# A change to a kernel

A Trainium2 kernel in raw Bass. Each change is traced through the code before it is run; then its result is given, and at the end why.

## The inputs

From the reference program:

~~~python
D_MODEL = 1024
BATCH = 1
SEQ = 256
DEPTH = 1
CHUNK = 64
HEAD_DIM = 64
N_HEADS_SB = 4
N_HEADS_CH = 8
CONV_CH = 256
CONV_WIDTH = 3
N_PREV_CHUNKS = 8
BAND = (N_PREV_CHUNKS + 1) * CHUNK
REL_CLIP = 128
Q_BLOCK = 128
D_SB = N_HEADS_SB * HEAD_DIM
D_CH = N_HEADS_CH * HEAD_DIM
D_MIX = D_SB + D_CH + CONV_CH
D_IN = 3 * D_SB + 3 * D_CH + 3 * CONV_CH
N_OUT_GROUPS = D_MIX // HEAD_DIM
D_FF = ((8 * D_MODEL // 3 + 255) // 256) * 256
EPS = 1e-6
GMLP_WIDTH = 768
GMLP_GROUPS = 4
GMLP_GROUP_DIM = GMLP_WIDTH // GMLP_GROUPS
GMLP_CHUNK = 128
HEADS_PER_GROUP = 4
DILATED_GROUPS = ((128, 1), (512, 4), (2048, 16))
N_ATTN_GROUPS = 3
N_ATTN_HEADS = N_ATTN_GROUPS * HEADS_PER_GROUP
ATTN_WIDTH = N_ATTN_HEADS * HEAD_DIM
ATTN_OUT_WIDTH = HEADS_PER_GROUP * HEAD_DIM
ATTN_BLOCK = 128
ROPE_THETA = 500000.0
ROT_DIM = HEAD_DIM // 4
N_BRANCHES = 2
IN_WIDTH = 2 * GMLP_WIDTH + 3 * ATTN_WIDTH + N_BRANCHES * D_MODEL
D_FF_2 = 2816
_drawn_inputs = setup_inputs
def setup_inputs(seed=0):
    out = dict(first_inputs(seed))
    for name, value in second_inputs(seed + 1).items():
        if name != "x":
            out[name + "_2"] = value
    return out
def setup_inputs(seed=0):
    import zlib
    import numpy as np
    out = dict(_drawn_inputs(seed))
    spreads = {}
    factors = {'q_norm_w': 4.219,
     'k_norm_w': 5.337,
     'out_norm_w': 3.388,
     'ffn_norm_w': 4.665,
     'mix_norm_g_2': 7.198,
     'gmlp_norm_g_2': 27.676,
     'ffn_norm_g_2': 16.537,
     'conv_b_2': 47.222,
     'final_norm_g_2': 8.111,
     'b_spatial_2': 3.419}
    for name, (base, spread) in spreads.items():
        noise = np.random.default_rng([zlib.crc32(name.encode()), seed]).standard_normal(out[name].shape)
        drawn = base * np.exp(spread * noise) if base else spread * noise
        out[name] = __import__('jax').numpy.asarray(drawn.astype(out[name].dtype))
    for name, factor in factors.items():
        out[name] = (out[name] * factor).astype(out[name].dtype)
    return out
~~~

## The kernel

This version passes the check below. Parts that the changes do not touch are left out, as marked.

~~~python
import concourse.bass as bass
from concourse import mybir
import numpy as np
F32 = mybir.dt.float32
F32R = mybir.dt.float32r
I32 = mybir.dt.int32
ALU = mybir.AluOpType
ACT = mybir.ActivationFunctionType
AX = mybir.AxisListType
D = 1024
FF = 2816
NF = FF // 128
KT = D // 128
EPS = 1e-6
BIG = 1.0e30
HOLD = 4
WARM = 10
UNIT = 1024
XT = 264
GROUPS_1 = [(0, 512), (512, 256), (768, 512), (1280, 512), (1792, 512)]
CONV_COLS = [2560, 2816, 2688, 2944, 2304, 2432]
GROUPS_2 = [(1536, 512), (2048, 256), (2304, 512), (2816, 256), (3072, 512), (3584, 256),
            (768, 512), (1280, 256)]
GATES_AHEAD = 2
GATE_COLS = 3840
V_ON, V_QK, V_CW, V_GG, V_C2, V_CB, V_N = 0, 8, 10, 16, 22, 88, 110
MAGIC = 1.5 * 2.0 ** 23
TWO_PI = 6.283185307179586
TP_HI = round(TWO_PI * 1024) / 1024
TP_LO = TWO_PI - TP_HI
PI_32 = 3.1415925
INV_FREQ = [1.0, 0.1939227432012558, 0.03760603070259094, 0.007292664609849453, 0.0014142135623842478,
            0.00027424818836152554, 5.3182957344688475e-05, 1.0313385246263351e-05]
TURNS = {8: -1.6105975943630455, 16: 2.3772461169130457, 24: -0.8939688666801969}
def split_angle(v):
    hi = round(TURNS[v] * 1024) / 1024
    return hi, TURNS[v] - hi
def ffn_steps():
    steps = [("up", 0)]
    for f in range(NF):
        steps.append(("gu" if f >= 4 else "g", f))
        if 0 <= f - 2 < NF - HOLD:
            steps.append(("dn", f - 2))
    return steps + [("dn", f) for f in range(NF - HOLD, NF)]
def merge_steps():
    steps = [("gate", d) for d in range(GATES_AHEAD)]
    for d in range(KT):
        if d + GATES_AHEAD < KT:
            steps.append(("gate", d + GATES_AHEAD))
        steps.append(("br", d))
        if 0 <= d - HOLD:
            steps.append(("out", d - HOLD))
    return steps + [("out", d) for d in range(KT - HOLD, KT)]
def weight_units():
    units = []
    def tiles(name, c0):
        units.append([(name, k, c0, 128) for k in range(KT)])
    def groups(name, cols):
        for c0, w in cols:
            per = UNIT // w
            for k in range(0, KT, per):
                units.append([(name, k + i, c0, w) for i in range(per)])
    def ffn(gate, up, up0, down):
        for what, f in ffn_steps():
            if what == "up":
                groups(up, [(up0, 512)])
            elif what == "dn":
                units.append([(down, f, 0, D)])
            else:
                tiles(gate, f * 128)
                if what == "gu":
                    tiles(up, up0 + f * 128)
    groups("w_in", GROUPS_1)
    for c0 in CONV_COLS:
# ... lines 75 to 92 left out
class Queue:
    def __init__(self, sem):
        self.sem, self.count, self.ops, self.seen = sem, 0, [], {}
    def wait(self, *tokens):
        for sem, value in tokens:
            if self.seen.get(sem.name, 0) < value:
                self.seen[sem.name] = value
                self.ops.append((None, sem, value))
    def __call__(self, fn, *tokens, inc=True):
        self.wait(*tokens)
        self.ops.append([fn, inc])
        if inc:
            self.count += 1
            return (self.sem, self.count)
    def mark(self):
        if not self.ops[-1][1]:
            self.ops[-1][1] = True
            self.count += 1
        return (self.sem, self.count)
    def dma(self, sem, value, fn, *tokens):
        self.wait(*tokens)
        self.ops.append((fn, sem))
        return (sem, value)
    def play(self, eng):
        for op in self.ops:
            if op[0] is None:
                eng.wait_ge(op[1], op[2])
            elif op[1] is True:
                op[0](eng).then_inc(self.sem, 1)
            elif op[1] is False:
                op[0](eng)
            else:
                op[0](eng).then_inc(op[1], 16)
def two_block_program(nc, T, out):
    units = weight_units()
    NU = len(units)
    NR, NH, LA = 4, 7, 5
    def at(off, name, shape, dt=F32):
        return nc.alloc_sbuf_tensor_at(name, shape, dt, offset=off)
    class Arena:
        def __init__(self, lo, hi=229360):
            self.lo, self.hi = lo, hi
        def __call__(self, name, shape, dt=F32):
            off, n = self.lo, 4
            for s in shape[1:]:
                n *= s
            grain = 512 if n >= 512 else 32
            off = (off + grain - 1) // grain * grain
            self.lo = off + (n + 31) // 32 * 32
            assert self.lo <= self.hi, (name, self.lo, self.hi)
            return at(off, name, shape, dt)
    M = Arena(16512)
    vec = M("vec", [128, V_N])
# ... lines 146 to 150 left out
    pos_i = M("pos_i", [128, 2], I32)
    raw = [M(f"raw{i}", [128, 2 * UNIT]) for i in range(NR)]
    whi = [M(f"whi{i}", [128, UNIT], F32R) for i in range(NH)]
    wlo = [M(f"wlo{i}", [128, UNIT], F32R) for i in range(NH)]
    xres = M("xres", [128, 2, D])
    xa_at = M.lo
    xa_h = M("xa_h", [128, KT, 256], F32R)
    xa_l = M("xa_l", [128, KT, 256], F32R)
    xb_at = M.lo
    xb_h = M("xb_h", [128, KT, 256], F32R)
    xb_l = M("xb_l", [128, KT, 256], F32R)
    xt = at(xb_at, "xt", [128, KT, XT])
    last = at(xa_at, "last", [128, D])
    junk = at(xa_at + 4096, "junk", [128, D])
    xsq = at(M.lo, "xsq", [128, KT, 256])
    gains = [M(f"gain{i}", [128, D]) for i in range(2)]
    ident = M("ident", [128, 128])
# ... lines 168 to 171 left out
    pb = [nc.alloc_psum_tensor(f"bank{i}", [128, 512], F32) for i in range(8)]
    def semaphore(name):
        return nc.alloc_semaphore(f"s_{name}")
    sraw = [semaphore(f"raw{i}") for i in range(NR)]
    P, A, V, G = [Queue(semaphore(n)) for n in ("pe", "act", "dve", "pool")]
    S = Queue(None)
    def mm(o, l, r, start, stop, *w, inc=False):
        return P(lambda e: e.matmul(o, l, r, start=start, stop=stop), *w, inc=inc)
    def mm3(o, lh, ll, rh, rl, first, last, *w):
        mm(o, lh, rh, first, False, *w)
        mm(o, lh, rl, False, False)
        mm(o, ll, rh, False, last)
    def tr(o, i):
        P(lambda e: e.transpose(o, i, ident[:, :]), id_tok, inc=False)
    def act(o, i, f, *w, **kw):
        return A(lambda e: e.activation(o, i, f, **kw), *w)
    def copy(o, i, *w, **kw):
        return act(o, i, ACT.Copy, *w, **kw)
    def vcopy(o, i, *w):
        return V(lambda e: e.tensor_copy(o, i), *w)
    def tt(q, o, a, b, op, *w):
        return q(lambda e: e.tensor_tensor(out=o, in0=a, in1=b, op=op), *w)
    def ts(q, o, a, s1, s2, op0, op1, *w):
        if op1 is None:
            return q(lambda e: e.tensor_scalar(o, a, s1, None, op0=op0), *w)
        return q(lambda e: e.tensor_scalar(o, a, s1, s2, op0=op0, op1=op1), *w)
    def stt(o, a, s, b, op0, op1, *w):
        return V(lambda e: e.scalar_tensor_tensor(out=o, in0=a, scalar=s, in1=b, op0=op0, op1=op1), *w)
    def rsum(o, i, *w):
        return V(lambda e: e.tensor_reduce(o, i, AX.X, ALU.add), *w)
    def reciprocal(o, i, *w):
        return V(lambda e: e.reciprocal(o, i), *w)
    def low(o, src, hi, *w):
        return tt(V, o, src, hi.bitcast(F32), ALU.subtract, *w)
    def low_gain(o, src, gain, hi, *w):
        return stt(o, src, gain, hi.bitcast(F32), ALU.mult, ALU.subtract, *w)
    def memset(o, v, *w):
        return G(lambda e: e.memset(o, v), *w)
    def select(o, pattern, op, fill, base, cm, *w):
        return G(lambda e: e.affine_select(out=o, in_=o, compare_op=op, fill=fill, base=base,
                                           pattern=pattern, channel_multiplier=cm), *w)
    def inv_sqrt(o, i, n, *w):
        return tt(G, o, i, half[:, 0:n], ALU.pow, half_tok, *w)
    def flat(ap):
        return ap.rearrange("p a b -> p (a b)")
    def by64(ap):
        return ap.rearrange("p (g d) -> p g d", d=64)
    def over64(ap):
        return ap.unsqueeze(2).broadcast_to([128, ap.shape[1], 64])
# ... lines 221 to 223 left out
    def load_to(c):
        while weights["load"] <= min(c, NU // 2 - 1):
            n = weights["load"]
            slot = raw[n % NR]
            split_before = [wlo_tok[2 * (n - NR) + 1]] if n >= NR else []
            loads[n % NR] += 1
            tok = S.dma(sraw[n % NR], 16 * loads[n % NR],
                        lambda e, n=n, slot=slot: e.dma_start(slot[:, :], T["w"][n]), *split_before)
            raw_tok[2 * n], raw_tok[2 * n + 1] = tok, tok
            weights["load"] += 1
    def load_half(q, u, i):
        c, o = u // 2, slice(u % 2 * UNIT + i * 512, u % 2 * UNIT + i * 512 + 512)
        raw_tok[u, i] = q.dma(semaphore(f"first{u}{i}"), 16, lambda e: e.dma_start(raw[c][:, o], T["w"][c][:, o]))
        weights["load"] = c + 1
    def load_unit(u):
        c, o = u // 2, slice(u % 2 * UNIT, u % 2 * UNIT + UNIT)
        raw_tok[u] = S.dma(semaphore(f"first{u}"), 16, lambda e: e.dma_start(raw[c][:, o], T["w"][c][:, o]))
        weights["load"] = c + 1
    def split_half(u, i):
        o = slice(i * 512, i * 512 + 512)
        src = raw[u // 2][:, u % 2 * UNIT + i * 512:u % 2 * UNIT + i * 512 + 512]
        h, l = whi[u][:, o], wlo[u][:, o]
        whi_tok[u, i] = copy(h, src, raw_tok[u, i])
        wlo_tok[u, i] = wlo_tok[u] = low(l, src, h, whi_tok[u, i])
        weights["split"] = u + 1
    def split_to(u):
        while weights["split"] <= min(u, NU - 1) and not weights["hold"]:
            n = weights["split"]
            if n >= NH and n - NH not in wfree:
                return
            c = n // 2
            src = raw[c % NR][:, (n % 2) * UNIT:(n % 2 + 1) * UNIT]
            h, l = whi[n % NH][:, :], wlo[n % NH][:, :]
            used_before = [wfree[n - NH]] if n >= NH else []
            whi_tok[n] = copy(h, src, raw_tok[n], *used_before)
            wlo_tok[n] = low(l, src, h, whi_tok[n])
            weights["split"] += 1
            if n % 2 == 1:
                load_to(c + NR)
    def next_units(n):
        weights["unit"] += n
        return list(range(weights["unit"] - n, weights["unit"]))
    def unit(u):
        split_to(u + LA)
        P.wait(wlo_tok[u])
        return whi[u % NH], wlo[u % NH]
    def release(u):
        wfree[u] = P.mark()
        return wfree[u]
    bank_free = {i: [] for i in range(8)}
    def token_unit(u, ts_, xh, xl, banks, ready):
        h, l = unit(u)
        w = units[u][0][3]
        for t in ts_:
            for i, (_, k, _, _) in enumerate(units[u]):
                first = bank_free[banks[t]] if k == 0 else []
                mm3(pb[banks[t]][:, 0:w], xh[:, k, t * 128:t * 128 + 128], xl[:, k, t * 128:t * 128 + 128],
                    h[:, i * w:(i + 1) * w], l[:, i * w:(i + 1) * w], k == 0, k == KT - 1, *first, *ready(k, t))
    def feature_unit(u, bank, c0, t0, t1, xh, xl, ready):
        h, l = unit(u)
        for k in range(KT):
            first = bank_free[bank] if k == 0 else []
            mm3(pb[bank][:, c0:c0 + t1 - t0], h[:, k * 128:k * 128 + 128], l[:, k * 128:k * 128 + 128],
                xh[:, k, t0:t1], xl[:, k, t0:t1], k == 0, k == KT - 1, *first, *ready(k))
    acc_tok = {}
    def out_unit(u, ts_, lh, ll, first, last, *w, halves=(0, 1)):
        h, l = unit(u)
        for t in ts_:
            for hf in halves:
                bank = 4 + 2 * t + hf
                mm3(pb[bank][:, :], lh[:, t * 128:t * 128 + 128], ll[:, t * 128:t * 128 + 128],
                    h[:, hf * 512:hf * 512 + 512], l[:, hf * 512:hf * 512 + 512], first, last,
                    *(bank_free[bank] if first else []), *w)
                if last:
                    acc_tok[t, hf] = P.mark()
    gain_tok, norm_tok = {}, {"x": [], "xn0": [], "xn1": [], "dst": []}
    ld_row = [semaphore(f"row{i}") for i in range(2)]
    rows = [0, 0]
    def load_gain(slot, name, *w):
        rows[slot] += 1
        gain_tok[name] = S.dma(ld_row[slot], 16 * rows[slot], lambda e: e.dma_start(
            gains[slot][:, :], T[name].broadcast_to([128, D])), *w)
    def add_norm(t, slot, name, to):
        sqs = []
        for hf in range(2):
# ... lines 309 to 317 left out
        for hf in range(2):
            c = slice(hf * 512, hf * 512 + 512)
            norm_tok[t, hf] = stt(to[:, c], xres[:, t, c], rstd[:, t:t + 1], gains[slot][:, c], ALU.mult, ALU.mult,
                                  g, gain_tok[name])
    def norm_transposes(t, dh, dl):
        for hf in range(2):
            bank = 2 + hf
# ... lines 325 to 337 left out
        if t == 1:
            weights["hold"] = False
    def held_out(held, slot, name, dst):
        n = len(held)
        for i, (u, lh, ll, w) in enumerate(held):
            weights["hold"] = i >= n - 2
            out_unit(u, (0,), lh, ll, False, i == n - 1, *w)
        add_norm(0, slot, name, xn)
        if dst is None:
            return last_out(held, slot, name)
        for i, (u, lh, ll, w) in enumerate(held):
            if i == n - 1 and dst is not None:
                norm_transposes(0, *dst)
            weights["hold"] = i >= n - 2
            if i < n - 2:
                split_to(u + NH - 1)
            out_unit(u, (1,), lh, ll, False, i == n - 1, *w)
            release(u)
        add_norm(1, slot, name, xn)
    def last_out(held, slot, name):
        sqs = []
        for hf in range(2):
# ... lines 360 to 369 left out
    ld = {n: semaphore(n) for n in ("vec", "x", "bias", "ws", "bb", "pos")}
    xt_tok = []
    def load_xt(k0, k1):
        tok = S.dma(semaphore(f"xt{k0}"), 16, lambda e: e.dma_start(xt[:, k0:k1, :], T["xt"][:, k0:k1, :]))
        xt_tok.extend([tok] * (k1 - k0))
# ... lines 375 to 389 left out
    N = Arena(phase)
# ... lines 391 to 401 left out
    bias = N("bias", [128, 8, 256])
# ... lines 403 to 417 left out
    cva = at(qb_at, "cva", [128, 2, 256])
    cvh = at(qb_at + 2048, "cvh", [128, 2, 256])
    cvy = at(kb_at, "cvy", [128, 2, 256])
# ... lines 421 to 438 left out
    def first_group(w, banks):
        for k in range(KT):
            u, o = k // 2, slice(k % 2 * 512, k % 2 * 512 + 512)
            h, l = whi[u][:, o], wlo[u][:, o]
            parts = ((xa_h, h, (xhi_tok[k], whi_tok[u, k % 2])), (xa_l, h, (xtok[k],)), (xa_h, l, (wlo_tok[u, k % 2],)))
            for i, (x, m, toks) in enumerate(parts):
                for t in range(2):
                    mm(pb[banks[t]][:, :], x[:, k, t * 128:t * 128 + 128], m, k == 0 and i == 0, k == KT - 1 and i == 2, *toks)
            if k % 2 == 1:
                release(u)
                split_to(LA + 1)
    def square_sum(i):
        k = 4 * i
        a = act(xsq[:, k:k + 4, :], xt[:, k:k + 4, 0:256], ACT.Square)
        v = tt(V, xsq[:, k:k + 2, :], xsq[:, k:k + 2, :], xsq[:, k + 2:k + 4, :], ALU.add, a)
        return tt(V, xsq[:, k, :], xsq[:, k, :], xsq[:, k + 1, :], ALU.add, v)
# ... lines 455 to 459 left out
    def rms_1():
        P.wait(*sq_tok, one_tok)
        for t in range(2):
            for i in range(2):
                mm(pb[7][:, t:t + 1], xsq[:, 4 * i, t * 128:t * 128 + 128], ones[:, 0:1], i == 0, i == 1)
        v = ts(V, mean[:, 0:2], pb[7][:, 0:2], 1.0 / D, EPS, ALU.mult, ALU.add, P.mark())
        bank_free[7] = [v]
        return inv_sqrt(rstd[:, 0:2], mean[:, 0:2], 2, v)
# ... lines 468 to 470 left out
        for half_, bank in ((0, 4), (1, 5)):
# ... lines 472 to 500 left out
    def sb_after(b):
        for h in (2 * b, 2 * b + 1):
            _, _, L, gm = wk[4 * (h % 2):4 * (h % 2) + 4]
            bank = 4 + h % 2
            o = pb[bank]
            mm(o[:, 0:256], tri[:, :], L[:, 0:256], True, False, sb["L", h], tri_tok, neg_tok, *bank_free[bank])
            mm(o[:, 128:256], negs[:, :], L[:, 256:384], False, True)
            p = mm(o[:, 256:384], tri[:, :], L[:, 256:384], True, True, inc=True)
            v = tt(V, gm[:, :], o[:, 0:384], gm[:, :], ALU.add, p, sb["g", h])
            bank_free[bank] = [v]
            sb["w", h] = act(gm[:, :], gm[:, :], ACT.Exp, v)
    def sb_out(h):
        gm = wk[4 * (h % 2) + 3]
        c = slice(h * 64, h * 64 + 64)
        o0, o1 = pb[7][:, h * 64:h * 64 + 64], pb[7][:, 256 + h * 64:256 + h * 64 + 64]
        mm(o0, gm[:, 0:128], va[:, 0, c], True, True, sb["w", h], *sb["v"], *bank_free[7])
        mm(o1, gm[:, 128:256], va[:, 0, c], True, False)
        sb["out", h] = [mm(o1, gm[:, 256:384], va[:, 1, c], False, True, inc=True)]
    finishes = [0]
    sq_free, ytok = {0: [], 1: []}, {}
    def finish(bank, kt, ptok, den_col=None, den_tok=None):
        n = finishes[0]
        finishes[0] += 1
        y, s2, m8, r8 = yt[n % 2], sq[n % 2], st[:, n, 0:8], st[:, n, 8:16]
        src, stok = pb[bank][:, :], ptok
        if den_tok is not None:
            stok = tt(V, by64(y[:, :]), by64(src), over64(rden[:, den_col:den_col + 8]), ALU.mult, ptok, den_tok)
            src = y[:, :]
        a = act(s2[:, :], src, ACT.Square, stok, *sq_free[n % 2], scale=0.125)
        v = rsum(m8, by64(s2[:, :]), a)
        sq_free[n % 2] = [v]
        g = ts(G, m8, m8, EPS, None, ALU.add, None, v)
        g = inv_sqrt(r8, m8, 8, g)
        v = []
        def scaled():
            v.append(tt(V, by64(y[:, :]), by64(src), over64(r8), ALU.mult, g, stok))
        def transposed():
            P.wait(*v)
            for b in range(2):
                for t in range(2):
                    c, i = b * 256 + t * 128, t * 256 + b * 128
                    tr(pb[bank][:, c:c + 128], y[:, i:i + 128])
            p = P.mark()
            gn = [vec[:, V_ON + kt + b:V_ON + kt + b + 1] for b in range(2)]
            for b in range(2):
                a = copy(xb_h[:, kt + b, :], pb[bank][:, b * 256:b * 256 + 256], p, scale=gn[b])
            for b in range(2):
                ytok[kt + b] = low_gain(xb_l[:, kt + b, :], pb[bank][:, b * 256:b * 256 + 256], gn[b],
                                        xb_h[:, kt + b, :], a)
            bank_free[bank] = [ytok[kt + 1]]
        return scaled, transposed
    ch = {}
    def head_norm(x, toks, n):
        m, r = hst[:, n, 0, :], hst[:, n, 1, :]
        for t in range(2):
            s2 = sq[t]
            a = act(s2[:, :], x[:, t, :], ACT.Square, toks[t], *sq_free[t], scale=0.125)
            v = rsum(m[:, 8 * t:8 * t + 8], by64(s2[:, :]), a)
            sq_free[t] = [v]
        g = ts(G, m, m, EPS, None, ALU.add, None, v)
        g = inv_sqrt(r, m, 16, g)
        return lambda: [tt(V, by64(x[:, t, :]), by64(x[:, t, :]), over64(r[:, 8 * t:8 * t + 8]), ALU.mult, g)
                        for t in range(2)]
    def ch_transposes(src, dst, toks, what):
        P.wait(*toks)
        for hf in range(2):
# ... lines 567 to 580 left out
        b, p0, bank, s = h // 2, 64 * (h % 2), 4 + h % 2, wk[h % 4]
# ... lines 582 to 585 left out
        for c0, c1, m0, t in ((0, 256, 0, 1), (256, 384, 128, 0)):
# ... lines 587 to 592 left out
        bank_free[bank] = [v]
    def ch_probs(h):
        bank, s, pt = 6 + h % 2, wk[h % 4], wk[4 + h % 4]
        used_before = ch["out", h - 4] if h >= 4 else sb["out", 2] + sb["out", 3]
        P.wait(ch["e", h], *bank_free[bank])
        for i in range(3):
            tr(pb[bank][:, i * 128:i * 128 + 128], s[:, i * 128:i * 128 + 128])
        p = P.mark()
        ch["T", h] = [p]
        ch["pT", h] = copy(pt[:, :], pb[bank][:, 0:384], p, *used_before)
        bank_free[bank] = [ch["pT", h]]
    def ch_out(h):
        bank, pt, c, o = 2 + h // 4, wk[4 + h % 4], slice(h * 64, h * 64 + 64), (h % 4) * 64
        o0, o1 = pb[bank][:, o:o + 64], pb[bank][:, 256 + o:256 + o + 64]
        mm(o1, pt[:, 0:128], vb[:, 0, c], True, False, ch["pT", h], *ch["v"], *bank_free[bank])
        mm(o1, pt[:, 128:256], vb[:, 1, c], False, True)
        ch["out", h] = [mm(o0, pt[:, 256:384], vb[:, 0, c], True, True, inc=True)]
    def ch_finish(g):
        v = V(lambda e: e.reciprocal(rden[:, g * 8:g * 8 + 8], den[:, g * 8:g * 8 + 8]), ch["e", 4 * g + 3])
        return finish(2 + g, 2 + 2 * g, ch["out", 4 * g + 3][0], 8 * g, v)
    cv = {}
    def conv_unit(n):
        bank, c0, ft, u = [0, 0, 1, 1, 0, 0][n], 256 * (n % 2), n // 2, next_units(1)[0]
        feature_unit(u, bank, c0, 0, 256, xa_h, xa_l, lambda k: [])
        p = release(u)
        if n in (1, 3):
            a = copy(cva[:, ft, :], pb[bank][:, 0:256], p)
            v = tt(V, cvh[:, ft, :], pb[bank][:, 256:512], cva[:, ft, :], ALU.mult, a)
            bank_free[bank] = [v]
            v = tt(V, cvh[:, ft, :], cvh[:, ft, :], r2bc[:, :], ALU.mult, v, cv["r2bc"])
            w = [vec[:, V_CW + ft * 3 + j:V_CW + ft * 3 + j + 1] for j in range(3)]
            v = ts(V, cvy[:, ft, :], cvh[:, ft, :], w[2], None, ALU.mult, None, v)
            v = stt(cvy[:, ft, 1:256], cvh[:, ft, 0:255], w[1], cvy[:, ft, 1:256], ALU.mult, ALU.add, v)
            v = stt(cvy[:, ft, 2:256], cvh[:, ft, 0:254], w[0], cvy[:, ft, 2:256], ALU.mult, ALU.add, v)
            cv["y", ft] = tt(V, cvy[:, ft, :], cvy[:, ft, :], rbc[:, :], ALU.mult, v)
        elif n in (4, 5):
            bank_free[bank] = []
            if n == 5:
                for ft in range(2):
                    v = tt(V, cvy[:, ft, :], pb[bank][:, ft * 256:ft * 256 + 256], cvy[:, ft, :], ALU.mult,
                           p, cv["y", ft])
                bank_free[bank] = [v]
                cv["out"] = v
    def rstd_rows():
        v = [ts(V, dgr[:, t, :], ident[:, :], rstd[:, t:t + 1], None, ALU.mult, None, id_tok, *rstd_tok)
             for t in range(2)]
        def rows():
            P.wait(*v, one_tok, *bank_free[7])
            for t in range(2):
                mm(pb[7][:, t * 128:t * 128 + 128], ones[:, :], dgr[:, t, :], True, True)
            a = copy(rbc[:, :], pb[7][:, 0:256], P.mark())
            bank_free[7] = [a]
            cv["r2bc"] = act(r2bc[:, :], rbc[:, :], ACT.Square, a)
        return rows
    def group_1(i, dst):
        w = GROUPS_1[i][1]
        banks = (2 * (i % 2), 2 * (i % 2) + 1)
# ... lines 650 to 751 left out
    us = next_units(KT)
    def mix_1(k):
        return us[k], xb_h[:, k, :], xb_l[:, k, :], [ytok[k]]
    for k in range(KT - HOLD):
# ... lines 756 to 760 left out
        elif k == 1:
            P.wait(cv["out"], *bank_free[1])
            for t in range(2):
                for ft in range(2):
                    c = t * 256 + ft * 128
                    tr(pb[1][:, c:c + 128], cvy[:, ft, t * 128:t * 128 + 128])
            cv_scaled, cv_finish = finish(1, 6, P.mark())
        elif k == 2:
            ch_finish_1()
            cv_scaled()
        elif k == 3:
            cv_finish()
    held_out([mix_1(k) for k in range(KT - HOLD, KT)], 0, "ffn_norm_w", (xa_h, xa_l))
    def ffn(xh, xl, activation, slot, name, dst, between=lambda f: None):
        arena = Arena(phase)
        hh = [arena(f"hh{name}{i}", [128, 256], F32R) for i in range(6)]
        hl = [arena(f"hl{name}{i}", [128, 256], F32R) for i in range(6)]
        hx = [arena(f"hx{name}{i}", [128, 256]) for i in range(2)]
        ga = [arena(f"ga{name}{i}", [128, 256]) for i in range(2)]
        ux = [arena(f"ux{name}{i}", [128, 512]) for i in range(2)]
        uf = arena(f"uf{name}", [128, 4, 256])
        plan = [(what, f, next_units({"up": 4, "gu": 2, "g": 1, "dn": 1}[what])) for what, f in ffn_steps()]
        done, htok, utok = {}, {}, []
        def gated(f, p):
            g, x, h, l, bank = ga[f % 2], hx[f % 2], hh[f % 6][:, :], hl[f % 6][:, :], (f + 2) % 4
            a = activation(f, g, bank, p)
            u = uf[:, f, :] if f < 4 else pb[bank][:, 256:512]
            v = tt(V, x[:, :], u, g[:, :], ALU.mult, a, *(utok if f < 4 else []))
            bank_free[bank] = [v]
            a = copy(h, x[:, :], v, *([done[f - 6]] if f >= 6 else []))
            htok[f] = low(l, x[:, :], h, a)
            between(f)
        def down(f):
            return hh[f % 6], hl[f % 6], [htok[f]]
        def ready(k, t=1):
            return [norm_tok["T", t, k // 4]]
        def up_transposes():
            for i in range(2):
                P.wait(*xtoks, *bank_free[i])
                for f in range(2):
                    for t in range(2):
                        c = f * 256 + t * 128
                        tr(pb[i][:, c:c + 128], ux[t][:, (2 * i + f) * 128:(2 * i + f) * 128 + 128])
                utok.append(copy(flat(uf[:, 2 * i:2 * i + 2, :]), pb[i][:, :], P.mark()))
                bank_free[i] = [utok[i]]
        us, xtoks = plan[0][2], []
        for t in range(2):
            for n, u in enumerate(us):
                if t == 0 and n == 3:
                    norm_transposes(1, xh, xl)
                token_unit(u, (t,), xh, xl, (0, 1), ready)
                if t == 1:
                    p = release(u)
            xtoks.append(copy(ux[t][:, :], pb[t][:, :], P.mark()))
            bank_free[t] = [xtoks[t]]
        for what, f, us in plan[1:]:
            if what == "dn":
                if f < NF - HOLD:
                    lh, ll, w = down(f)
                    out_unit(us[0], (0, 1), lh, ll, f == 0, False, *w)
                    done[f] = release(us[0])
                continue
            bank = (f + 2) % 4
            for j, u in enumerate(us):
                if j == 1:
                    bank_free[bank] = []
                feature_unit(u, bank, 256 * j, 0, 256, xh, xl, ready)
                p = release(u)
            if f == 0:
                up_transposes()
            gated(f, p)
        held_out([(us[0], *down(f)) for what, f, us in plan[-HOLD:]], slot, name, dst)
    def silu(f, g, bank, p):
        return act(g[:, :], pb[bank][:, 0:256], ACT.Silu, p)
    C = Arena(phase + 24 * 1024)
    ws = C("ws", [128, 4, 128])
    bb = C("bb", [128, 6, 128])
    dmask = C("dmask", [128, 3, 256])
    dist_i = C("dist_i", [128, 256], I32)
    dist = C("dist", [128, 256])
# ... lines 841 to 861 left out
    def step(o, a, s1, s2, op0, op1=None, *w):
        return ts(G, o, a, s1, s2, op0, op1, *w, (G.sem, G.count))
    def plus(o, a, b, op=ALU.add):
        return tt(G, o, a, b, op, (G.sem, G.count))
    def nearest(o, a, scale):
        step(o, a, scale, MAGIC, ALU.mult, ALU.add)
        step(o, o, MAGIC, None, ALU.subtract)
    def take(o, a, n, c):
        step(x_, n, -c, None, ALU.mult)
        plus(o, a, x_)
# ... lines 872 to 903 left out
    ang_tok = [step(c_, c_, TWO_PI / 4, None, ALU.add)]
    def sines(f):
        if f == 12:
            a = act(rope[:, :, 0, :].rearrange("p t i -> p i t"), ang[:, 1, :].rearrange("p (i t) -> p i t", t=2),
                    ACT.Sin, *ang_tok)
            rope_tok.append(a)
            a = act(rope[:, :, 1, :].rearrange("p t i -> p i t"), ang[:, 0, :].rearrange("p (i t) -> p i t", t=2),
                    ACT.Sin)
            rope_tok.append(a)
    rope_tok = []
    ffn(xa_h, xa_l, silu, 1, "mix_norm_g_2", (xb_h, xb_l), sines)
    load_gain(1, "final_norm_g_2", norm_tok[1, 0], norm_tok[1, 1])
    qtok = at(xa_at, "qtok", [128, 2, 768])
    ktok = at(xa_at + 6144, "ktok", [128, 2, 768])
    N = Arena(C.lo)
    qt = N("qt", [128, 6, 256])
    kt = N("kt", [128, 6, 256])
    sc = [N(f"sc{i}", [128, 768]) for i in range(2)]
    pt = [N(f"pt{i}", [128, 768]) for i in range(2)]
    K = Arena(C.lo)
    sg = [K(f"sg{i}", [128, 512]) for i in range(4)]
# ... lines 925 to 933 left out
    uT = N2("uT", [128, 6, 256])
# ... lines 935 to 939 left out
    ready_x = lambda k, t: [norm_tok["T", t, k // 4]]
    done = {}
    def group_2(i, dst, c0, func=ACT.Copy):
        w = GROUPS_2[i][1]
        banks = (2 * i % 3, (2 * i + 1) % 3)
        us = next_units(w // 128)
        if i == 0:
            for n, u in enumerate(us):
                if n == 3:
                    norm_transposes(1, xb_h, xb_l)
                token_unit(u, (0,), xb_h, xb_l, banks, ready_x)
        for u in us:
            token_unit(u, (1,) if i == 0 else (0, 1), xb_h, xb_l, banks, ready_x)
            p = release(u)
            if u == us[-1]:
                done[i] = []
                for t in range(2):
                    a = act(dst[:, t, c0:c0 + w], pb[banks[t]][:, 0:w], func, p)
                    bank_free[banks[t]] = [a]
                    done[i].append(a)
            yield
    def rotate(x, toks):
# ... lines 962 to 972 left out
        return r
    def qk_transposes(src, dst, b, bank, toks, scale):
        P.wait(*toks, *bank_free[bank])
        for i in range(2):
            for t in range(2):
                tr(pb[bank][:, i * 256 + t * 128:i * 256 + t * 128 + 128], src[:, t, (b + i) * 128:(b + i) * 128 + 128])
        p = P.mark()
        if scale is not None:
            r = copy(flat(dst[:, b:b + 2, :]), pb[bank][:, :], p, scale=scale)
        else:
            r = vcopy(flat(dst[:, b:b + 2, :]), pb[bank][:, :], p)
        bank_free[bank] = [r]
        return r
    STEPS = [(p, t) for p in range(2) for t in (1, 0)]
    dl = {}
# ... lines 988 to 1002 left out
            def least(o, i, mask, start, res, *w):
                return V(lambda e: e.tensor_tensor_reduce(o, i, mask, 1.0, start, ALU.add, ALU.min, res), *w)
# ... lines 1005 to 1019 left out
    def dl_probs(m):
        t = STEPS[m][1]
        nb = 6 if t else 3
        for i in range(2):
            P.wait(dl["p", m, i])
            for bank, b0, b1 in ((4 + 2 * i, 0, min(nb, 4)), (5 + 2 * i, 4, nb)):
                if b0 >= b1:
# ... lines 1027 to 1036 left out
    def dl_out(m):
        p, t = STEPS[m]
        kts = 2 if t else 1
        for g in range(3):
            for k in range(kts):
                b = g * kts + k
                for i in range(2):
                    c = (4 * g + 2 * p + i) * 64
                    mm(pb[3][64 * i:64 * i + 64, p * 256 + t * 128:p * 256 + t * 128 + 128], vtok[:, k, c:c + 64],
                       pt[i][:, b * 128:b * 128 + 128], b == 0, b == 3 * kts - 1, dl["pT", m, i, 0 if b < 4 else 4],
                       *done[4], *done[5], *(bank_free[3] if m == 0 else []))
        dl["out", m] = [P.mark()]
    def dl_finish():
        o = flat(xa_h[:, 6:8, :])
        a = copy(o, pb[3][:, :], *dl["out", 3])
        branch_tok.append(low(flat(xa_l[:, 6:8, :]), pb[3][:, :], o, a))
        bank_free[3] = [branch_tok[-1]]
    branch_tok = []
    def v_norm():
        for t in range(2):
            junk = flat(uT[:, 3 * t:3 * t + 3, :])
            junk_tok.append(act(junk, zv[:, t, :], ACT.Square, *done[6], *done[7], scale=768.0 ** -0.5,
                            accum_out=vst[:, t:t + 1]))
        g = ts(G, vst[:, 2:4], vst[:, 0:2], EPS, None, ALU.add, None, *junk_tok)
        g = inv_sqrt(vst[:, 4:6], vst[:, 2:4], 2, g)
        return [ts(V, zv[:, t, :], zv[:, t, :], vst[:, 4 + t:5 + t], None, ALU.mult, None, g) for t in range(2)]
    mixed_tok, junk_tok = {}, []
    def token_mix(i, toks):
        bank = 4 + i
# ... lines 1066 to 1076 left out
    def token_gate(i):
        bank, y = 4 + i, yy[i % 2]
        for c in (2 * i, 2 * i + 1):
            o = (c % 2) * 256
            v = stt(y[:, o:o + 256].rearrange("p (t s) -> p t s", t=2),
                    pb[bank][:, o:o + 256].rearrange("p (t s) -> p t s", t=2), vec[:, V_GG + c:V_GG + c + 1],
                    bb[:, c, :].unsqueeze(1).broadcast_to([128, 2, 128]), ALU.mult, ALU.add, mixed_tok[i], bb_tok, *gate_old[i % 2])
        bank_free[bank] = [v]
        v = tt(V, y[:, :], y[:, :], flat(uT[:, 2 * i:2 * i + 2, :]), ALU.mult, v, u_tok[i])
        o = flat(xa_h[:, 2 * i:2 * i + 2, :])
        a = copy(o, y[:, :], v)
        gate_old[i % 2] = [a]
        branch_tok.append(low(flat(xa_l[:, 2 * i:2 * i + 2, :]), y[:, :], o, a))
    gate_old = {0: [], 1: []}
    u_tok = {}
    def u_unit(c):
        bank = (c // 2) % 3
        u = next_units(1)[0]
        if c % 2 == 1:
            bank_free[bank] = []
        feature_unit(u, bank, 256 * (c % 2), 0, 256, xb_h, xb_l, lambda k: ready_x(k, 0) + ready_x(k, 1))
        p = release(u)
        if c % 2 == 1:
            u_tok[c // 2] = act(flat(uT[:, c - 1:c + 1, :]), pb[bank][:, :], ACT.Gelu, p, *junk_tok)
            bank_free[bank] = [u_tok[c // 2]]
    for i, (dst, c0) in enumerate(((qtok, 0), (qtok, 512))):
        for _ in group_2(i, dst, c0):
            pass
    qr = rotate(qtok, done[0] + done[1])
    for n, _ in enumerate(group_2(2, ktok, 0)):
        if n == 2:
            qT_tok = [qk_transposes(qtok, qt, 0, 4, qr, -0.125), qk_transposes(qtok, qt, 2, 5, qr, -0.125)]
# ... lines 1109 to 1148 left out
    u_unit(5)
    token_gate(1)
    token_gate(2)
    held = []
    sg_tok, m_tok, sum_tok = {}, {}, {}
    def merge_gate(d):
        bank = d % 2
        for b, u in enumerate(next_units(2)):
            if b == 1:
                bank_free[bank] = []
            feature_unit(u, bank, 256 * b, 0, 256, xb_h, xb_l, lambda k: [])
            p = release(u)
        sg_tok[d] = act(sg[d % 4][:, :], pb[bank][:, :], ACT.Sigmoid, p, *sum_tok.get(d - 4, []))
        bank_free[bank] = [sg_tok[d]]
    def merge(d):
        bank, u = 2 + d % 2, next_units(1)[0]
        h, l = unit(u)
        P.wait(*branch_tok, *bank_free[bank])
        for k in range(KT):
            c = 0 if k < 6 else 256
            mm3(pb[bank][:, c:c + 256], h[:, k * 128:k * 128 + 128], l[:, k * 128:k * 128 + 128],
                xa_h[:, k, :], xa_l[:, k, :], k in (0, 6), k in (5, 7))
        p = release(u)
        v = tt(V, mt[:, :], pb[bank][:, :], sg[d % 4][:, :], ALU.mult, p, sg_tok[d])
        bank_free[bank] = [v]
        x, h, l = mx[d % 2], mh[d % 6][:, :], ml[d % 6][:, :]
        v = tt(V, x[:, :], mt[:, 0:256], mt[:, 256:512], ALU.add, v)
        sum_tok[d] = [v]
        a = copy(h, x[:, :], v, *out_done.get(d - 6, []))
        m_tok[d] = low(l, x[:, :], h, a)
    out_done = {}
    for what, d in merge_steps():
# ... lines 1181 to 1184 left out
        else:
            u = next_units(1)[0]
            if d < KT - HOLD:
                out_unit(u, (0, 1), mh[d % 6], ml[d % 6], d == 0, False, m_tok[d])
                out_done[d] = [release(u)]
            else:
                held.append((u, mh[d % 6], ml[d % 6], [m_tok[d]]))
    held_out(held, 0, "ffn_norm_g_2", (xb_h, xb_l))
    def conv_gelu(f, g, bank, p):
        w = [vec[:, V_C2 + 3 * f + j:V_C2 + 3 * f + j + 1] for j in range(3)]
        a = act(g[:, :], pb[bank][:, 0:256], ACT.Identity, p, scale=w[2], bias=vec[:, V_CB + f:V_CB + f + 1])
        v = stt(g[:, 1:256], pb[bank][:, 0:255], w[1], g[:, 1:256], ALU.mult, ALU.add, a)
        v = stt(g[:, 2:256], pb[bank][:, 0:254], w[0], g[:, 2:256], ALU.mult, ALU.add, v)
        return act(g[:, :], g[:, :], ACT.Gelu, v)
    ffn(xb_h, xb_l, conv_gelu, 1, "final_norm_g_2", None)
    ends = []
    for t in range(2):
        for hf in range(2):
            c = slice(hf * 512, hf * 512 + 512)
            s = semaphore(f"out{t}{hf}")
            src = (xn if t == 0 else last)[:, c]
            ends.append(S.dma(s, 16, lambda e, src=src, t=t, c=c: e.dma_start(out[:, t, c], src), norm_tok[t, hf]))
    S.wait(*ends)
# ... lines 1208 to 1211 left out
        def _(e):
            S.play(e)
        @block.tensor
        def _(e):
            P.play(e)
        @block.scalar
        def _(e):
            A.play(e)
        @block.vector
        def _(e):
            V.play(e)
        @block.gpsimd
        def _(e):
            G.play(e)
def host_layout(I):
    def tiles(v):
        return v.reshape(-1, 128).T
# ... lines 1229 to 1232 left out
        for name, k, c0, n in pieces:
# ... lines 1234 to 1241 left out
    qk = np.stack([np.tile(I[n][0], 2) for n in ("q_norm_w", "k_norm_w")], axis=1)
# ... lines 1243 to 1245 left out
    vec = np.concatenate([tiles(I["out_norm_w"][0]), qk, taps1,
                          tiles(I["gmlp_norm_g_2"][0]), taps2, tiles(I["conv_b_2"][0])], axis=1)
# ... lines 1248 to 1261 left out
def kernel(**inputs):
# ... lines 1263 to 1267 left out
    for n, a in laid.items():
        a = np.ascontiguousarray(a)
        arrays[f"in_{n}_dram"] = a
        args[n] = nc.dram_tensor(f"in_{n}_dram", a.shape, mybir.dt.from_np(a.dtype), kind="ExternalInput").ap()
    out = nc.dram_tensor("out_0_dram", (128, 2, D), F32, kind="ExternalOutput").ap()
# ... lines 1273 to 1276 left out
~~~

## The check

Each version is built for the chip and then run in the instruction-level simulator with its race detector on. The run must end, and the outputs must be finite and agree with the reference within bounds. A version can fail by a data race, a semaphore race, a deadlock, NaN or inf, wrong values, a read of memory that it has not written, or a refusal by the build. The simulator fills memory that was never written with NaN and refuses most reads of bytes that still belong to an earlier tile.

## Change 1, to the kernel above

~~~diff
--- before.py
+++ after.py
@@ -154,11 +154,11 @@
     wlo = [M(f"wlo{i}", [128, UNIT], F32R) for i in range(NH)]
     xres = M("xres", [128, 2, D])
     xa_at = M.lo
-    xa_h = M("xa_h", [128, KT, 256], F32R)
-    xa_l = M("xa_l", [128, KT, 256], F32R)
+    xa = M("xa", [128, KT, 2, 256], F32R)
+    xa_h, xa_l = xa[:, :, 0, :], xa[:, :, 1, :]
     xb_at = M.lo
-    xb_h = M("xb_h", [128, KT, 256], F32R)
-    xb_l = M("xb_l", [128, KT, 256], F32R)
+    xb = M("xb", [128, KT, 2, 256], F32R)
+    xb_h, xb_l = xb[:, :, 0, :], xb[:, :, 1, :]
     xt = at(xb_at, "xt", [128, KT, XT])
     last = at(xa_at, "last", [128, D])
     junk = at(xa_at + 4096, "junk", [128, D])
@@ -263,8 +263,17 @@
     def next_units(n):
         weights["unit"] += n
         return list(range(weights["unit"] - n, weights["unit"]))
+    pending = []
+    def later(fn):
+        pending.append(fn)
+    def run_pending():
+        now = list(pending)
+        pending.clear()
+        for fn in now:
+            fn()
     def unit(u):
         split_to(u + LA)
+        run_pending()
         P.wait(wlo_tok[u])
         return whi[u % NH], wlo[u % NH]
     def release(u):
@@ -279,12 +288,24 @@
                 first = bank_free[banks[t]] if k == 0 else []
                 mm3(pb[banks[t]][:, 0:w], xh[:, k, t * 128:t * 128 + 128], xl[:, k, t * 128:t * 128 + 128],
                     h[:, i * w:(i + 1) * w], l[:, i * w:(i + 1) * w], k == 0, k == KT - 1, *first, *ready(k, t))
-    def feature_unit(u, bank, c0, t0, t1, xh, xl, ready):
+    def feature_unit(u, bank, x, ready):
         h, l = unit(u)
         for k in range(KT):
-            first = bank_free[bank] if k == 0 else []
-            mm3(pb[bank][:, c0:c0 + t1 - t0], h[:, k * 128:k * 128 + 128], l[:, k * 128:k * 128 + 128],
-                xh[:, k, t0:t1], xl[:, k, t0:t1], k == 0, k == KT - 1, *first, *ready(k))
+            c = slice(k * 128, k * 128 + 128)
+            both = (pb[bank][:, :], h[:, c], flat(x[:, k, :, :]))
+            cross = (pb[bank][:, 0:256], l[:, c], x[:, k, 0, :])
+            if k == KT - 1:
+                mm(*cross, False, False, *ready(k))
+                mm(*both, False, True)
+            else:
+                mm(*both, k == 0, False, *(bank_free[bank] if k == 0 else []), *ready(k))
+                mm(*cross, False, False)
+        return release(u)
+    def join(o, bank, p, *w):
+        a = copy(o, pb[bank][:, 256:512], p, *w)
+        v = tt(V, o, pb[bank][:, 0:256], o, ALU.add, a)
+        bank_free[bank] = [v]
+        return v
     acc_tok = {}
     def out_unit(u, ts_, lh, ll, first, last, *w, halves=(0, 1)):
         h, l = unit(u)
@@ -612,27 +633,22 @@
         return finish(2 + g, 2 + 2 * g, ch["out", 4 * g + 3][0], 8 * g, v)
     cv = {}
     def conv_unit(n):
-        bank, c0, ft, u = [0, 0, 1, 1, 0, 0][n], 256 * (n % 2), n // 2, next_units(1)[0]
-        feature_unit(u, bank, c0, 0, 256, xa_h, xa_l, lambda k: [])
-        p = release(u)
-        if n in (1, 3):
-            a = copy(cva[:, ft, :], pb[bank][:, 0:256], p)
-            v = tt(V, cvh[:, ft, :], pb[bank][:, 256:512], cva[:, ft, :], ALU.mult, a)
-            bank_free[bank] = [v]
+        bank, ft = n % 2, n // 2 if n < 4 else n - 4
+        p = feature_unit(next_units(1)[0], bank, xa, lambda k: [])
+        if n in (0, 2):
+            join(cva[:, ft, :], bank, p)
+        elif n in (1, 3):
+            v = join(cvh[:, ft, :], bank, p)
+            v = tt(V, cvh[:, ft, :], cvh[:, ft, :], cva[:, ft, :], ALU.mult, v)
             v = tt(V, cvh[:, ft, :], cvh[:, ft, :], r2bc[:, :], ALU.mult, v, cv["r2bc"])
             w = [vec[:, V_CW + ft * 3 + j:V_CW + ft * 3 + j + 1] for j in range(3)]
             v = ts(V, cvy[:, ft, :], cvh[:, ft, :], w[2], None, ALU.mult, None, v)
             v = stt(cvy[:, ft, 1:256], cvh[:, ft, 0:255], w[1], cvy[:, ft, 1:256], ALU.mult, ALU.add, v)
             v = stt(cvy[:, ft, 2:256], cvh[:, ft, 0:254], w[0], cvy[:, ft, 2:256], ALU.mult, ALU.add, v)
             cv["y", ft] = tt(V, cvy[:, ft, :], cvy[:, ft, :], rbc[:, :], ALU.mult, v)
-        elif n in (4, 5):
-            bank_free[bank] = []
-            if n == 5:
-                for ft in range(2):
-                    v = tt(V, cvy[:, ft, :], pb[bank][:, ft * 256:ft * 256 + 256], cvy[:, ft, :], ALU.mult,
-                           p, cv["y", ft])
-                bank_free[bank] = [v]
-                cv["out"] = v
+        else:
+            v = join(cvh[:, ft, :], bank, p, cv["y", ft])
+            cv["out"] = tt(V, cvy[:, ft, :], cvh[:, ft, :], cvy[:, ft, :], ALU.mult, v)
     def rstd_rows():
         v = [ts(V, dgr[:, t, :], ident[:, :], rstd[:, t:t + 1], None, ALU.mult, None, id_tok, *rstd_tok)
              for t in range(2)]
@@ -771,7 +787,8 @@
         elif k == 3:
             cv_finish()
     held_out([mix_1(k) for k in range(KT - HOLD, KT)], 0, "ffn_norm_w", (xa_h, xa_l))
-    def ffn(xh, xl, activation, slot, name, dst, between=lambda f: None):
+    def ffn(x, activation, slot, name, dst, between=lambda f: None):
+        xh, xl = x[:, :, 0, :], x[:, :, 1, :]
         arena = Arena(phase)
         hh = [arena(f"hh{name}{i}", [128, 256], F32R) for i in range(6)]
         hl = [arena(f"hl{name}{i}", [128, 256], F32R) for i in range(6)]
@@ -779,17 +796,32 @@
         ga = [arena(f"ga{name}{i}", [128, 256]) for i in range(2)]
         ux = [arena(f"ux{name}{i}", [128, 512]) for i in range(2)]
         uf = arena(f"uf{name}", [128, 4, 256])
+        gr = [arena(f"gr{name}{i}", [128, 256]) for i in range(2)] if activation is conv_gelu else ga
         plan = [(what, f, next_units({"up": 4, "gu": 2, "g": 1, "dn": 1}[what])) for what, f in ffn_steps()]
-        done, htok, utok = {}, {}, []
-        def gated(f, p):
-            g, x, h, l, bank = ga[f % 2], hx[f % 2], hh[f % 6][:, :], hl[f % 6][:, :], (f + 2) % 4
-            a = activation(f, g, bank, p)
-            u = uf[:, f, :] if f < 4 else pb[bank][:, 256:512]
-            v = tt(V, x[:, :], u, g[:, :], ALU.mult, a, *(utok if f < 4 else []))
-            bank_free[bank] = [v]
-            a = copy(h, x[:, :], v, *([done[f - 6]] if f >= 6 else []))
-            htok[f] = low(l, x[:, :], h, a)
+        done, htok, utok, g_tok, x_tok, finish_gate = {}, {}, [], {}, {}, {}
+        def gate(f, p):
+            v = join(gr[f % 2][:, :], gate_bank(f), p)
+            later(lambda: gate_after(f, v))
+        def gate_after(f, v):
+            g_tok[f], finish_gate[f] = activation(f, ga[f % 2], gr[f % 2], v)
+            if f < 4:
+                later(lambda: product(f, uf[:, f, :], *utok))
+        def up(f, p):
+            g = finish_gate[f]()
+            v = join(hx[f % 2][:, :], gate_bank(f) + 1, p, htok[f - 2])
+            x_tok[f] = tt(V, hx[f % 2][:, :], hx[f % 2][:, :], ga[f % 2][:, :], ALU.mult, v, g)
+            later(lambda: split_product(f))
+        def product(f, u, *w):
+            g = finish_gate[f]()
+            x_tok[f] = tt(V, hx[f % 2][:, :], u, ga[f % 2][:, :], ALU.mult, g, *w)
+            split_product(f)
+        def split_product(f):
+            x, h, l = hx[f % 2][:, :], hh[f % 6][:, :], hl[f % 6][:, :]
+            a = copy(h, x, x_tok[f], *([done[f - 6]] if f >= 6 else []))
+            htok[f] = low(l, x, h, a)
             between(f)
+        def gate_bank(f):
+            return (f + 2) % 4 if f < 4 else (2 * f + 2) % 4
         def down(f):
             return hh[f % 6], hl[f % 6], [htok[f]]
         def ready(k, t=1):
@@ -820,18 +852,24 @@
                     out_unit(us[0], (0, 1), lh, ll, f == 0, False, *w)
                     done[f] = release(us[0])
                 continue
-            bank = (f + 2) % 4
-            for j, u in enumerate(us):
-                if j == 1:
-                    bank_free[bank] = []
-                feature_unit(u, bank, 256 * j, 0, 256, xh, xl, ready)
-                p = release(u)
+            p = feature_unit(us[0], gate_bank(f), x, ready)
             if f == 0:
                 up_transposes()
-            gated(f, p)
+            gate(f, p)
+            if f >= 4:
+                up(f, feature_unit(us[1], gate_bank(f) + 1, x, ready))
+        while pending:
+            run_pending()
         held_out([(us[0], *down(f)) for what, f, us in plan[-HOLD:]], slot, name, dst)
-    def silu(f, g, bank, p):
-        return act(g[:, :], pb[bank][:, 0:256], ACT.Silu, p)
+    def silu(f, g, raw_g, v):
+        a = act(g[:, :], raw_g[:, :], ACT.Silu, v)
+        return a, lambda: a
+    def conv_gelu(f, g, raw_g, v):
+        w = [vec[:, V_C2 + 3 * f + j:V_C2 + 3 * f + j + 1] for j in range(3)]
+        a = act(g[:, :], raw_g[:, :], ACT.Identity, v, scale=w[2], bias=vec[:, V_CB + f:V_CB + f + 1])
+        v = stt(g[:, 1:256], raw_g[:, 0:255], w[1], g[:, 1:256], ALU.mult, ALU.add, a)
+        v = stt(g[:, 2:256], raw_g[:, 0:254], w[0], g[:, 2:256], ALU.mult, ALU.add, v)
+        return v, lambda: act(g[:, :], g[:, :], ACT.Gelu, v)
     C = Arena(phase + 24 * 1024)
     ws = C("ws", [128, 4, 128])
     bb = C("bb", [128, 6, 128])
@@ -911,7 +949,7 @@
                     ACT.Sin)
             rope_tok.append(a)
     rope_tok = []
-    ffn(xa_h, xa_l, silu, 1, "mix_norm_g_2", (xb_h, xb_l), sines)
+    ffn(xa, silu, 1, "mix_norm_g_2", (xb_h, xb_l), sines)
     load_gain(1, "final_norm_g_2", norm_tok[1, 0], norm_tok[1, 1])
     qtok = at(xa_at, "qtok", [128, 2, 768])
     ktok = at(xa_at + 6144, "ktok", [128, 2, 768])
@@ -1047,9 +1085,9 @@
                        *done[4], *done[5], *(bank_free[3] if m == 0 else []))
         dl["out", m] = [P.mark()]
     def dl_finish():
-        o = flat(xa_h[:, 6:8, :])
-        a = copy(o, pb[3][:, :], *dl["out", 3])
-        branch_tok.append(low(flat(xa_l[:, 6:8, :]), pb[3][:, :], o, a))
+        o, src = xa_h[:, 6:8, :], pb[3][:, :].rearrange("p (k t) -> p k t", k=2)
+        a = copy(o, src, *dl["out", 3])
+        branch_tok.append(low(xa_l[:, 6:8, :], src, o, a))
         bank_free[3] = [branch_tok[-1]]
     branch_tok = []
     def v_norm():
@@ -1082,23 +1120,18 @@
                     pb[bank][:, o:o + 256].rearrange("p (t s) -> p t s", t=2), vec[:, V_GG + c:V_GG + c + 1],
                     bb[:, c, :].unsqueeze(1).broadcast_to([128, 2, 128]), ALU.mult, ALU.add, mixed_tok[i], bb_tok, *gate_old[i % 2])
         bank_free[bank] = [v]
-        v = tt(V, y[:, :], y[:, :], flat(uT[:, 2 * i:2 * i + 2, :]), ALU.mult, v, u_tok[i])
-        o = flat(xa_h[:, 2 * i:2 * i + 2, :])
-        a = copy(o, y[:, :], v)
+        pair = flat(uT[:, 2 * i:2 * i + 2, :])
+        a = act(pair, pair, ACT.Gelu, u_tok[i])
+        v = tt(V, y[:, :], y[:, :], pair, ALU.mult, v, a)
+        o, src = xa_h[:, 2 * i:2 * i + 2, :], y[:, :].rearrange("p (k t) -> p k t", k=2)
+        a = copy(o, src, v)
         gate_old[i % 2] = [a]
-        branch_tok.append(low(flat(xa_l[:, 2 * i:2 * i + 2, :]), y[:, :], o, a))
+        branch_tok.append(low(xa_l[:, 2 * i:2 * i + 2, :], src, o, a))
     gate_old = {0: [], 1: []}
     u_tok = {}
     def u_unit(c):
-        bank = (c // 2) % 3
-        u = next_units(1)[0]
-        if c % 2 == 1:
-            bank_free[bank] = []
-        feature_unit(u, bank, 256 * (c % 2), 0, 256, xb_h, xb_l, lambda k: ready_x(k, 0) + ready_x(k, 1))
-        p = release(u)
-        if c % 2 == 1:
-            u_tok[c // 2] = act(flat(uT[:, c - 1:c + 1, :]), pb[bank][:, :], ACT.Gelu, p, *junk_tok)
-            bank_free[bank] = [u_tok[c // 2]]
+        p = feature_unit(next_units(1)[0], c % 3, xb, lambda k: ready_x(k, 0) + ready_x(k, 1))
+        u_tok[c // 2] = join(uT[:, c, :], c % 3, p, *junk_tok)
     for i, (dst, c0) in enumerate(((qtok, 0), (qtok, 512))):
         for _ in group_2(i, dst, c0):
             pass
@@ -1152,16 +1185,15 @@
     held = []
     sg_tok, m_tok, sum_tok = {}, {}, {}
     def merge_gate(d):
-        bank = d % 2
         for b, u in enumerate(next_units(2)):
-            if b == 1:
-                bank_free[bank] = []
-            feature_unit(u, bank, 256 * b, 0, 256, xb_h, xb_l, lambda k: [])
-            p = release(u)
-        sg_tok[d] = act(sg[d % 4][:, :], pb[bank][:, :], ACT.Sigmoid, p, *sum_tok.get(d - 4, []))
-        bank_free[bank] = [sg_tok[d]]
+            bank = (2 * d + b) % 3
+            p = feature_unit(u, bank, xb, lambda k: [])
+            v = join(sg[d % 4][:, 256 * b:256 * b + 256], bank, p, *sum_tok.get(d - 4, []))
+        later(lambda: squash(d, v))
+    def squash(d, v):
+        sg_tok[d] = act(sg[d % 4][:, :], sg[d % 4][:, :], ACT.Sigmoid, v)
     def merge(d):
-        bank, u = 2 + d % 2, next_units(1)[0]
+        bank, u = 3, next_units(1)[0]
         h, l = unit(u)
         P.wait(*branch_tok, *bank_free[bank])
         for k in range(KT):
@@ -1190,13 +1222,7 @@
             else:
                 held.append((u, mh[d % 6], ml[d % 6], [m_tok[d]]))
     held_out(held, 0, "ffn_norm_g_2", (xb_h, xb_l))
-    def conv_gelu(f, g, bank, p):
-        w = [vec[:, V_C2 + 3 * f + j:V_C2 + 3 * f + j + 1] for j in range(3)]
-        a = act(g[:, :], pb[bank][:, 0:256], ACT.Identity, p, scale=w[2], bias=vec[:, V_CB + f:V_CB + f + 1])
-        v = stt(g[:, 1:256], pb[bank][:, 0:255], w[1], g[:, 1:256], ALU.mult, ALU.add, a)
-        v = stt(g[:, 2:256], pb[bank][:, 0:254], w[0], g[:, 2:256], ALU.mult, ALU.add, v)
-        return act(g[:, :], g[:, :], ACT.Gelu, v)
-    ffn(xb_h, xb_l, conv_gelu, 1, "final_norm_g_2", None)
+    ffn(xb, conv_gelu, 1, "final_norm_g_2", None)
     ends = []
     for t in range(2):
         for hf in range(2):
~~~

### Trace

1. The hunks in order.
- `xa`/`xb` become `[128, KT, 2, 256]` with high and low interleaved per k, and `xa_h` and the others are views.
- `pending`/`later`/`run_pending` are added, and `unit` runs them between `split_to` and `P.wait`.
- `feature_unit` now fills a whole 512-column bank and releases its unit. `join` is new (ACT copy, then DVE add).
- `conv_unit` uses banks `n % 2` and buffers cva, cvh, cvy.
- `ffn` gets `gr`, `gate`, `gate_after`, `up`, `product`, `split_product` and `gate_bank`.
- `silu` and `conv_gelu` return a token and a finisher.
- `dl_finish` and `token_gate` use 3-D APs, and Gelu moves into `token_gate`.
- `u_unit` uses banks `c % 3`. `merge_gate` uses banks `(2d+b) % 3`, and `merge` uses bank 3.

2. Layout in bytes. The old `xa_h` and `xa_l` took 8192 each; `xa` takes 8·2·256·4 = 16384, on the same grain, so `xb_at`, `xsq` and the gains do not move. Pair k now sits at 2048k. `xt` (8448 bytes) covers xb for k = 0..4; its readers run at the start, and `finish` writes xb after P tokens issued far later. `last` and `junk` cover k = 0..3. The last `ffn` works on xb, so xa is dead there. The body of `last_out` is left out.

3. Does the new layout break the aliases `qtok` (0..6144) and `ktok` (6144..12288)? `token_gate(0)` now writes 0..4096, gate 1 writes 4096..8192, gate 2 writes 8192..12288, and `dl_finish` writes 12288..16384. Formerly gate 0 touched both qtok (k = 0,1 high) and ktok (low at 8192), so ktok had to be dead by then. `dl_finish` has left ktok entirely. Its copy waits `dl["out", 3]`, a PE token issued after the q and k transposes that fed the scores. Buffers declared in the left-out lines cannot be checked.

4. `feature_unit` arithmetic. For k = 0, `both` starts all 512 columns: h·xh in 0:256, h·xl in 256:512. `cross` adds l·xh in 0:256 with start False. For k = 7, `cross` comes first and `both` stops the whole bank. One group starts the bank, and the Trainium skill's PSUM page says a first matmul clears bits over the whole 2 KiB bank, so no second group's start can wipe it. The moving operand `flat(x[:, k, :, :])` is 512 contiguous columns, the stated maximum. `ready(k)` comes before the first use for k = 0 and k = 7 alike.

5. `join`. ACT reads 256:512 after `p`; DVE reads 0:256 after `a`, with one PSUM input and one SBUF input. The Trainium skill's PSUM page counts two engines in one bank as a collision; the wait on `a` separates them, and `bank_free[bank] = [v]` holds PE back. Both reads are covered, since v follows a.

6. Convolution. n = 0 joins cva[0]; n = 1 joins cvh[0], multiplies by cva[0], then by r2bc, matching the old product. For n = 4, ACT overwrites cvh[0] only after `cv["y", 0]`, so the DVE readers of cvh have finished. `cv["out"]` from n = 5 is a later DVE count than n = 4's. The tail's `P.wait(cv["out"], *bank_free[1])` matches bank 1. One new fact: cva, at `qb_at`, is now written at n = 0, not n = 1. It waits for a PE token of conv unit 0, which covers q transposes issued before. The call order is in left-out lines, so this stays open but unproven.

7. FFN, first trips. f = 0: `gate(0)` joins gr[0] from bank 2. f = 1's `unit` runs `gate_after(0)`, which queues `product(0)`. f = 2's `unit` runs `product(0)` (htok[0]) and `gate_after(1)`; then `gate(2)` joins gr[0]. With silu, gr is ga: does ACT overwrite ga[0] while DVE reads it for x_tok[0]? `split_product(0)` already put `copy(h, x, x_tok[0])` on ACT's in-order queue, so ACT has waited. `dn 0` finds htok[0], then runs `product(1)` and `gate_after(2)`. g3 runs `product(2)`; `dn 1` has htok[1].

8. Middle and last trips. f = 4: g4's `unit` runs `product(3)`; gate bank (2·4+2)%4 = 2, up bank 3. `gate_after(4)` runs at the up unit, so `finish_gate[4]` exists. hx[0] is rewritten after `htok[2]`, set. split 4 runs in `dn 2`. f = 6: split 6 runs inside `dn 4` and needs `done[0]`, set. f = 20 has no dn behind it; split 20 runs at g21's `unit` with done[14] set. split 21 runs in `while pending` with done[15]. All of htok[18..21] exist for `held_out`. f = 5 uses banks 0 and 1, disjoint from the accumulators in 4..7.

9. `conv_gelu` with a separate `gr`. DVE reads gr[f%2]; Gelu(f) on ACT waits that v, and it is enqueued before `join` f+2: product(0) before gate(2), up(4) before gate(6). ga[f%2] is rewritten by Identity after split f-2 made ACT wait x_tok. Space: hh, hl, hx, ga, ux and uf total 6+6+2+2+4+4 = 24 KiB, so gr lies at phase+24 KiB, on `ws`. `ws` is a token-mixing operand and dead in the second `ffn`; the write waits a PE token issued after that use. The first `ffn` allocates no gr, so `ws` survives it. `conv_gelu` is defined before either call.

10. Can the deferral make a cycle? Every token passed must already exist in Python when the wait is enqueued, so waits point only backwards across the queues. `split_to` likewise returns unless `n - NH` is in `wfree`. That rules out a cycle from these lines.

11. Merge. gate 0 uses banks 0, 1; gate 1 uses 2, 0; gate 7 uses 2, 0. The sequence gate 0, gate 1, gate 2, br 0 runs `squash(0)` at gate 1's first `unit`, before `sg_tok[0]` is read. `v` in the lambda is b = 1's. sg is rewritten after `sum_tok[d-4]`, whose branch is already enqueued. Bank 3 alone waits `bank_free[3]`, including that of `dl_finish`.

12. u units. `u_tok[0]` ends as c = 1's DVE token, which follows c = 0's. Gelu in place on `pair` waits it, and the product waits `a`. The copy for c = 0 takes `*junk_tok` as it stands at that call, one unit earlier than before; had `v_norm` been called between units 0 and 1, its junk would overwrite uT[0]. The call lines are left out. The 3-D copies have equal shapes [128, 2, 256] on both sides.

13. Weighing. No printed line gives a fault. The riskiest new access is the ACT rewrite of the shared gr/ga buffer, closed by the earlier `copy(h, x, x_tok[f], ...)` on the same queue. What remains is the earlier first write of cva and uT[0], whose call order is unseen. The forecast is a pass.

Verdict before the run: it passes the check (chance of passing: 77 in 100).

### Result

The version passed the check. It also gave the right result on a Trainium2 chip.

## Why change 1 passed

A near version failed with a data race:

~~~text
RaceCondition: Single-core race (core 0)
READ(cvh_122) without proper synchronization with prior op WRITE(cvh_122) which is DVE instruction #95, but this READ is only synchronized with DVE instructions through #93.
Prior Instruction I-5834 : DVE TensorTensor wait:S[s_act]>=89 out=[dt.float32@cvh_122_set:[[512, 128], [1, 256]]] in=[dt.float32@bank1_set:[[512, 128], [1, 256]], dt.float32@cvh_122_set:[[512, 128], [1, 256]]] op=AluOpType.add  update:S[s_dve]++1
Current Instruction I-5835 : DVE TensorTensor out=[dt.float32@cvh_122_set:[[512, 128], [1, 256]]] in=[dt.float32@cvh_122_set:[[512, 128], [1, 256]], dt.float32@cva_121_set:[[512, 128], [1, 256]]] op=AluOpType.mult  update:S[s_dve]++1
~~~

From that version to this one:

~~~diff
--- before.py
+++ after.py
@@ -640,5 +640,5 @@
         elif n in (1, 3):
             v = join(cvh[:, ft, :], bank, p)
-            v = tt(V, cvh[:, ft, :], cvh[:, ft, :], cva[:, ft, :], ALU.mult)
+            v = tt(V, cvh[:, ft, :], cvh[:, ft, :], cva[:, ft, :], ALU.mult, v)
             v = tt(V, cvh[:, ft, :], cvh[:, ft, :], r2bc[:, :], ALU.mult, v, cv["r2bc"])
             w = [vec[:, V_CW + ft * 3 + j:V_CW + ft * 3 + j + 1] for j in range(3)]
~~~

The place most easily broken is the new DVE chain after `join` in `conv_unit`. For n = 1 and 3, `join` ends with a DVE add that writes `cvh[:, ft, :]`, and the next DVE instruction multiplies that buffer by `cva`. In this version the multiply carries `v`, the token of the add: `cva[:, ft, :], ALU.mult, v)`. So `V` waits for the add to finish. A DVE count that reaches `v` also covers the earlier add that filled `cva`.

The near version drops only that `v`. Its message names the pair: I-5834, the add from `bank1` into `cvh_122`, is DVE #95, and I-5835, the multiply, has no wait and is synchronized only through #93. The following line, times `r2bc`, does pass `v`, but the multiply has read by then.

The rule is from the skill's Vector page: program order and the DRAIN do not make a same-engine read after write safe; a semaphore does. The message applies the same rule. This version passed the check and gave the right result on a chip; the near version on a chip is not run.

The trace in hindsight. The forecast was right. Steps 5 and 6 came nearest: 5 ordered the two reads inside `join`, and 6 followed cvh[0] through both multiplies, but neither named the `v` between the join's add and the first multiply, the token the near version lacks. Recounts agree: 24 KiB before `gr`, `xt` 8448 bytes, gate banks 0,1 then 2,0, and split 21 with done[15]. Steps 3, 6, 9 and 12 leaned on left-out lines (other buffers, the call order of conv unit 0, the ws reader, `v_norm`). The pass settles for the simulator the doubts in 6 and 12 about the earlier first writes of cva and uT[0]; the chip gave the right result too.

To carry over. Where a change adds a DVE instruction that reads what the DVE instruction just before it wrote, check that a wait or an explicit drain orders it after that writer, be it on the writer's token or on the token of an instruction that itself waited for the writer: queue order alone does not make the read safe.
